# A change to a kernel

A Trainium2 kernel in raw Bass. Each change is traced through the code before it is run; then its result is given, and at the end why.

## The inputs

From the reference program:

~~~python
D_MODEL = 1024
BATCH = 1
SEQ = 256
DEPTH = 2
GRID_W = 64
NA_HEADS = 8
NA_HEAD_DIM = 64
NA_WIDTH = NA_HEADS * NA_HEAD_DIM
NA_KR_MAX = 8
NA_KW = 16
HY_WIDTH = 512
HY_SHORT = 3
HY_POS_BANDS = 16
HY_POS_DIM = 1 + 2 * HY_POS_BANDS
HY_FFN_HIDDEN = 64
HY_DECAY_TARGET = 1e-2
HY_FAST_PCT = 0.3
HY_SLOW_PCT = 1.5
HY_FILTER_SCALE = 0.03
N_BRANCHES = 2
IN_WIDTH = 3 * NA_WIDTH + 3 * HY_WIDTH + N_BRANCHES * D_MODEL
PEER_HEADS = 8
PEER_NKEYS = 128
PEER_N = PEER_NKEYS * PEER_NKEYS
PEER_DKEY = 256
PEER_TOPK = 16
PEER_CHUNK = 128
EPS = 1e-6
kernel_name = "hybrid_na_hyena_peer_encoder"
_drawn_inputs = setup_inputs
def setup_inputs(seed: int = 0) -> dict:
    key = jax.random.key(seed)
    ks = iter(jax.random.split(key, 32))
    def nrm(shape, scale):
        return jax.random.normal(next(ks), shape, jnp.float32) * scale
    return {
        "x": nrm((BATCH, SEQ, D_MODEL), 1.0),
        "norm1_g": 1.0 + nrm((DEPTH, D_MODEL), 0.02),
        "w_in": nrm((DEPTH, D_MODEL, IN_WIDTH), D_MODEL ** -0.5),
        "gate_b": nrm((DEPTH, N_BRANCHES, D_MODEL), 0.02),
        "na_q_g": 1.0 + nrm((DEPTH, NA_HEAD_DIM), 0.02),
        "na_k_g": 1.0 + nrm((DEPTH, NA_HEAD_DIM), 0.02),
        "na_rpb": nrm((DEPTH, NA_HEADS, 2 * NA_KR_MAX - 1, 2 * NA_KW - 1), 0.02),
        "hy_conv_w": nrm((DEPTH, HY_SHORT, 3 * HY_WIDTH), HY_SHORT ** -0.5),
        "hy_conv_b": nrm((DEPTH, 3 * HY_WIDTH), 0.02),
        "hy_w1": nrm((DEPTH, HY_POS_DIM, HY_FFN_HIDDEN), HY_POS_DIM ** -0.5),
        "hy_b1": nrm((DEPTH, HY_FFN_HIDDEN), 0.02),
        "hy_freq": 1.0 + nrm((DEPTH, HY_FFN_HIDDEN), 0.02),
        "hy_w2": nrm((DEPTH, HY_FFN_HIDDEN, HY_FFN_HIDDEN), HY_FFN_HIDDEN ** -0.5),
        "hy_b2": nrm((DEPTH, HY_FFN_HIDDEN), 0.02),
        "hy_w3": nrm((DEPTH, HY_FFN_HIDDEN, 2 * HY_WIDTH), HY_FILTER_SCALE * HY_FFN_HIDDEN ** -0.5),
        "hy_bias": nrm((DEPTH, HY_WIDTH), 1.0),
        "w_up_na": nrm((DEPTH, NA_WIDTH, D_MODEL), NA_WIDTH ** -0.5),
        "w_up_hy": nrm((DEPTH, HY_WIDTH, D_MODEL), HY_WIDTH ** -0.5),
        "w_out": nrm((DEPTH, D_MODEL, D_MODEL), D_MODEL ** -0.5),
        "norm2_g": 1.0 + nrm((DEPTH, D_MODEL), 0.02),
        "peer_wq": nrm((DEPTH, D_MODEL, PEER_HEADS * PEER_DKEY), D_MODEL ** -0.5),
        "peer_subkeys": nrm((DEPTH, PEER_HEADS, 2, PEER_NKEYS, PEER_DKEY // 2), (PEER_DKEY // 2) ** -0.5),
        "peer_u": nrm((DEPTH, PEER_N, D_MODEL), D_MODEL ** -0.5),
        "peer_v": nrm((DEPTH, PEER_N, D_MODEL), D_MODEL ** -0.5),
    }
def setup_inputs(seed=0):
    import zlib
    import numpy as np
    out = dict(_drawn_inputs(seed))
    spreads = {}
    factors = {'gate_b': 8.0,
     'na_q_g': 8.0,
     'na_k_g': 8.0,
     'na_rpb': 8.0,
     'hy_b1': 8.0,
     'hy_freq': 8.0,
     'hy_b2': 8.0,
     'norm2_g': 8.0,
     'peer_wq': 2.918,
     'peer_subkeys': 2.918,
     'peer_u': 3.248,
     'peer_v': 2.905}
    for name, (base, spread) in spreads.items():
        noise = np.random.default_rng([zlib.crc32(name.encode()), seed]).standard_normal(out[name].shape)
        drawn = base * np.exp(spread * noise) if base else spread * noise
        out[name] = __import__('jax').numpy.asarray(drawn.astype(out[name].dtype))
    for name, factor in factors.items():
        out[name] = (out[name] * factor).astype(out[name].dtype)
    return out
~~~

## The kernel

This version passes the check below. Parts that the changes do not touch are left out, as marked.

~~~python
import math
from contextlib import ExitStack
import numpy as np
import concourse.bass as bass
from concourse import mybir
from concourse.alu_op_type import AluOpType as ALU
P = 128
D = 1024
S = 256
DEPTH = 2
GRID_W = 64
ROWS = S // GRID_W
NH = 8
HD = 64
KR_MAX = 8
KW = 16
HW = 512
BANDS = 16
POS = 1 + 2 * BANDS
FFN = 64
PH = 8
NK = 128
TOPK = 16
EPS = 1e-6
KT = D // P
TT = S // P
RING = 4
HT = D // 2
T_QK, T_V, T_HY, T_GATE = 0, 8, 12, 24
T_UP, T_OUT, T_WQ, T_U = 40, 48, 56, 72
T_VT = T_U + NK
TILES = T_VT + NK
GROUPS = TILES // RING
AHEAD = 2
SORTED = 52
ROUTED = 60
FULL, SHORT = 3, 4
CANDS = FULL * TOPK + (TOPK - FULL) * SHORT
ONES = 8
LOW_AT = 80
PACE = 233
TOK = 4
# ... lines 43 to 50 stand in the diff
WARM = 20
F32 = mybir.dt.float32
BF16 = mybir.dt.bfloat16
F32R = mybir.dt.float32r
U32 = mybir.dt.uint32
ACT = mybir.ActivationFunctionType
AX = mybir.AxisListType.X
POOL_TILES = T_VT
LOWEST = -3.0e38
MAGIC = 1.5 * 2.0 ** 23
TWO_PI_HI = 6.28125
TWO_PI_LO = 2.0 * math.pi - TWO_PI_HI
PI_BELOW = 3.1415925
class Signal:
    def __init__(self, sem, per_layer):
        self.sem, self.per_layer = sem, per_layer
    def at(self, layer, count):
        return layer * self.per_layer + count
def encoder_kernel(nc, x_in, stream, subkeys, cols, ffn_cols, w1_in, w2_in, w3_in, skip_in, rpb_in,
                   pos_in, dft_in, decay_in, spread_in, mask_in, mats_in, iota_in, out):
    ctx = ExitStack()
    with ctx:
        def sb(name, shape, dt=F32):
            return ctx.enter_context(nc.sbuf_tensor(name, shape, dt))
        def sem(name):
            return ctx.enter_context(nc.semaphore(name))
        def sig(name, per_layer):
            return Signal(sem(name), per_layer)
        arena_at = (nc.sbuf_base + 31) // 32 * 32
        arena = sb("arena", [P, NK * S])
        ring = sb("ring", [P, RING, D])
        xT = sb("xT", [P, KT, S])
        act_parts = sb("act_parts", [P, 2, KT, S], F32R)
        act_hi, act_lo = act_parts[:, 0, :, :], act_parts[:, 1, :, :]
        w_hi = sb("w_hi", [P, 2 * AHEAD, HT], F32R)
        w_lo = sb("w_lo", [P, 2 * AHEAD, HT], F32R)
        e_hi = sb("e_hi", [P, AHEAD, S], F32R)
        e_lo = sb("e_lo", [P, AHEAD, S], F32R)
        mats = sb("mats", [P, 3, P])
        iota = sb("iota", [P, P])
        iota_k = sb("iota_k", [P, TOPK])
        eps_col = sb("eps_col", [P, 1])
        iota_t = sb("iota_t", [P, NK, 2], BF16)
        cols_sb = sb("cols_sb", [P, DEPTH, N_COLS])
        half_gate_b = sb("half_gate_b", [P, DEPTH, 16])
        v_rms = sb("v_rms", [P, 3, TT])
        norm_tmp = sb("norm_tmp", [P, 3, S])
        soft = sb("soft", [P, 2, 3, TT])
        slotT = sb("slotT", [P, 5, S], BF16)
        table_dummy = sb("table_dummy", [P, 1])
        token_col = sb("token_col", [P, 1])
        place_u = sb("place_u", [P, PH * TOPK], U32)
        weight_u = sb("weight_u", [P, PH * TOPK])
        weights_out = nc.dram_tensor("weights_out", (NK * NK * S, 1), F32, kind="Internal").ap()
# ... lines 105 to 108 left out
        bank = [ctx.enter_context(nc.psum_tensor(f"bank{i}", [P, 512], F32)) for i in range(8)]
# ... lines 110 to 143 left out
        h1, h2, arg, turns = part(61, P), part(62, P), part(63, P), part(64, P)
# ... lines 145 to 170 left out
        pick = part(112, PH * TOPK, TOPK)
        top_s = part(120, 2 * PH, TOPK)
        top_i = part(121, 2 * PH, TOPK, dt=U32)
        top_if = part(122, PH, 2, TOPK)
        place_f = part(123, PH * TOPK)
        best_i = part(123.5, PH, TOPK, dt=U32)
        rank = part(124, 2, PH * TOPK, dt=U32)
        rank_f = part(125, 2, PH * TOPK)
        best_all = part(126, TT, PH * TOPK)
        expd = part(127, TT, PH * TOPK)
# ... lines 181 to 185 left out
        iota_ps = bank[4][:, NK:NK + TOPK]
        index_ps = bank[4][:, S:2 * S].rearrange("p (h s k) -> p h s k", s=2, k=TOPK)
        second_ps = bank[5][:, 0:PH * TOPK].rearrange("p (h k) -> p h k", k=TOPK)
# ... lines 189 to 212 left out
        lo_ready = [sig(f"lo_ready{half}", TILES) for half in range(2)]
# ... lines 214 to 285 left out
        places_made = sem("places_made")
        spread_out = sem("spread_out")
# ... lines 288 to 306 left out
        def _(sp):
            def load(n, slot):
                sp.dma_start(ring[:, slot, :], stream[bass.ds(n, 1), :, :].rearrange("a p n -> (a p) n")
                             ).then_inc(ring_full[slot].sem, 16)
            def refill(turn, slot):
                for half in range(2):
                    sp.wait_ge(lo_ready[half].sem, turn * RING + (slot + 1 - RING))
                load(turn * RING + slot, slot)
            def layer_loads(l):
# ... lines 316 to 328 left out
                def taps(slot):
                    if slot == 0:
                        small(taps_in, spread, spread_in)
                    elif slot == 1:
                        small(taps_in, w3, w3_in[at].rearrange("a p b n -> (a p) b n"))
                    elif slot == 3:
                        small(taps_in, skip[0:1, :], skip_in[at, :])
                        small(taps_in, decay[:, :, :], decay_in)
                for slot in range(RING):
                    refill(l * GROUPS + 1, slot)
                    taps(slot)
                for r in range(ROWS):
                    for slot in (2 * (r % 2), 2 * (r % 2) + 1):
                        refill(l * GROUPS + 2 + r // 2, slot)
                        if slot % 2 == 0:
                            offsets(r)
                small(tables_in, mask, mask_in)
                for slot in range(RING):
                    refill(l * GROUPS + 4, slot)
                    if slot % 2 == 0:
                        two = slice(slot, slot + 2)
                        small(tables_in, dft[:, two, :, :], dft_in[:, two, :, :])
                with sp.Fori(l * GROUPS + 5, (l + 1) * GROUPS) as turn:
                    for slot in range(RING):
                        refill(turn, slot)
            def load_x(b):
                two = slice(2 * b, 2 * b + 2)
                sp.dma_start(xT[:, two, :], x_in[:, two, :]).then_inc(x_loaded[b], 16)
            def load_half(tile, half):
                columns = slice(half * HT, (half + 1) * HT)
                sp.dma_start(ring[:, tile, columns], stream[tile:tile + 1, :, columns].rearrange("a p n -> (a p) n")
                             ).then_inc((head_loaded[tile], ring_full[tile].sem)[half], 16)
            load_half(0, 0)
            load_x(0)
            load_half(1, 0)
            load_x(1)
            load_x(2)
            load_half(0, 1)
            load_x(3)
            load_half(1, 1)
            sp.dma_start(iota[:, :], iota_in).then_inc(iota_in_sbuf, 16)
            sp.dma_start(mats[:, :, :], mats_in).then_inc(mats_loaded, 16)
            load(2, 2)
            load(3, 3)
            for l in range(DEPTH):
                layer_loads(l)
                if l + 1 < DEPTH:
                    for slot in range(RING):
                        refill((l + 1) * GROUPS, slot)
            for b in range(KT // 2):
                two = slice(2 * b, 2 * b + 2)
                sp.wait_ge(x_summed.sem, x_summed.at(DEPTH - 1, b + 1))
                sp.dma_start(out[:, two, :], xT[:, two, :]).then_inc(stored, 16)
            sp.wait_ge(stored, 16 * (KT // 2))
        def low_parts(eng, l, i, tile, halves=(0, 1)):
            for half in halves:
                eng.wait_ge(hi_ready.sem, hi_ready.at(l, i * (2 * RING) + (2 * tile + half + 1)))
                part_ = 2 * (tile % AHEAD) + half
                eng.tensor_tensor(w_lo[:, part_, :], ring[:, tile % RING, half * HT:(half + 1) * HT],
                                  w_hi[:, part_, :].bitcast(F32), ALU.subtract).then_inc(lo_ready[half].sem, 1)
        @block.gpsimd
        def _(pool):
            def low_half(l, tile, half, nr):
                pool.wait_ge(hi_ready.sem, hi_ready.at(l, nr))
                part_ = 2 * (tile % AHEAD) + half
                pool.tensor_tensor(w_lo[:, part_, :], ring[:, tile % RING, half * HT:(half + 1) * HT],
                                   w_hi[:, part_, :].bitcast(F32), ALU.subtract).then_inc(lo_ready[half].sem, 1)
            def pool_layer(l):
                if l:
                    pool.wait_ge(layer_chain, l)
                for half in range(2):
                    for tile in range(AHEAD):
# ... lines 401 to 419 stand in the diff
                        "p a t -> p (a t)"), e_hi[:, n % AHEAD, :].bitcast(F32), ALU.subtract
                        ).then_inc(e_lo_ready.sem, 1)
                expert_low(0, 0)
# ... lines 423 to 439 stand in the diff
            def high_wait(l, i, tile):
                slot = ring_full[tile % RING]
                act.wait_ge(slot.sem, slot.at(l, i * 16 + 16 * (tile // RING + 1)))
                if tile >= AHEAD:
                    act.wait_ge(tile_done.sem, tile_done.at(l, i * RING + (tile + 1 - AHEAD)))
            def high_half(tile, half):
                nc.scalar.activation(w_hi[:, 2 * (tile % AHEAD) + half, :],
                                     ring[:, tile % RING, half * HT:(half + 1) * HT], ACT.Copy
                                     ).then_inc(hi_ready.sem, 1)
            def high_parts(l, i, tile):
                high_wait(l, i, tile)
                for half in range(2):
                    high_half(tile, half)
            act.dma_start(cols_sb[:, :, :], cols).then_inc(cols_in, 16)
            def act_layer(l):
                n_split = [0]
                col = cols_sb[:, l, :]
                def split_next():
                    n = n_split[0]
                    n_split[0] += 1
                    high_parts(l, 0, n)
                def link(ins):
                    steps[0] += 1
                    ins.then_inc(act_chain, 1)
                    act.wait_ge(act_chain, steps[0])
                def root(tmp, src, n, done):
                    nc.scalar.activation(tmp[0:n, 0, :], src, ACT.Sqrt, bias=eps_col[0:n, :]).then_inc(done, 1)
                def load_table(function):
                    nc.scalar.activation(table_dummy[:, :], eps_col[:, :], function)
                def tile_wait(tile):
                    assert n_split[0] == tile + AHEAD
                    split_next()
                def copy_tile(tile, m, dst):
                    tile_wait(tile)
                    nc.scalar.activation(dst, bank[m % 4][:, 0:S], ACT.Copy).then_inc(tile_copied.sem, 1)
                def raw_high(n, k, src):
                    gain = (C_G1, C_G2)[n - 1]
                    nc.scalar.activation(raw_hi[n][:, k, :], src, ACT.Copy,
                                         scale=col[:, gain + k:gain + k + 1]).then_inc(raw_hi_ready.sem, 1)
                def x_pair(b):
                    if l:
                        return delta[b][:, :]
                    return xT[:, 2 * b:2 * b + 2, :].rearrange("p a t -> p (a t)")
                def raw_high_pair(b):
                    if l:
                        act.wait_ge(x_summed.sem, x_summed.at(l - 1, b + 1))
                    else:
                        act.wait_ge(x_loaded[b], 16)
# ... lines 488 to 512 left out
                def first_half(tile):
                    slot = ring_full[tile]
                    if l:
                        act.wait_ge(slot.sem, slot.at(l, 16))
# ... lines 517 to 523 left out
                def second_half(tile):
                    if not l:
                        slot = ring_full[tile]
                        act.wait_ge(slot.sem, slot.at(l, 16))
# ... lines 528 to 530 left out
                def next_halves(tile, between):
                    slot = ring_full[tile]
                    act.wait_ge(slot.sem, slot.at(l, 16))
# ... lines 534 to 683 left out
                def query_low(w, s, first=False):
                    act.wait_ge(tile_done.sem, tile_done.at(l, w * RING + (T_WQ + s + 1)))
                    if not first:
# ... lines 687 to 701 left out
                with act.Fori(2, (T_U - T_WQ) // RING) as w:
# ... lines 703 to 710 left out
                def first_low(i, n):
                    act.wait_ge(tile_done.sem, tile_done.at(l, i * RING + (T_U + n + 1)))
                    nc.scalar.activation(first_lo[:, n % RING, :], bank[n % 4][:, S:2 * S], ACT.Copy
                                         ).then_inc(first_lo_ready.sem, 1)
                def gelu(i, n):
                    act.wait_ge(first_sum.sem, first_sum.at(l, i * RING + (n + 1)))
                    nc.scalar.activation(experts[:, bass.ds(i * RING + n, 1), :].rearrange("p a t -> p (a t)"),
                                         bank[n % 4][:, 0:S], ACT.Gelu_apprx_tanh).then_inc(gelu_done.sem, 1)
                def gelus(first, count):
                    with act.Fori(0, count // RING) as i:
                        for s in range(RING):
                            first_low(i, first + s)
                            high_parts(l, i, T_U + first + s + AHEAD)
                            gelu(i, first + s - 2)
                def expert_high(i, n):
                    nc.scalar.activation(e_hi[:, n % AHEAD, :], experts[:, bass.ds(i * RING + n, 1), :].rearrange(
                        "p a t -> p (a t)"), ACT.Copy).then_inc(e_hi_ready.sem, 1)
                def late_gelu(i, n, to=fresh):
                    act.wait_ge(tile_done.sem, tile_done.at(l, i * RING + (T_U + ROUTED + n + 1)))
                    nc.scalar.activation(u_lo[:, n % 2, :], bank[n % 2][:, S:2 * S], ACT.Copy
                                         ).then_inc(u_lo_ready.sem, 1)
                    high_parts(l, i, T_U + ROUTED + n + AHEAD)
# ... lines 733 to 738 left out
                for n in range(RING):
                    first_low(0, n)
                    high_parts(l, 0, T_U + n + AHEAD)
# ... lines 742 to 744 left out
                for n in range(SORTED - 2 * RING, SORTED):
                    first_low(0, n)
                    high_parts(l, 0, T_U + n + AHEAD)
# ... lines 748 to 761 left out
                with act.Fori(0, TGROUPS // RING) as i:
# ... lines 763 to 770 left out
                def v_parts(i, n):
                    act.wait_ge(tile_done.sem, tile_done.at(l, i * RING + (T_VT + n + 1)))
                    expert_high(i, n + AHEAD)
                    high_parts(l, i, T_VT + n + AHEAD)
# ... lines 775 to 778 left out
                with act.Fori(0, NK // RING - 2) as i:
# ... lines 780 to 803 left out
        def _(dve):
# ... lines 805 to 808 left out
            def dve_layer(l):
# ... lines 810 to 814 left out
                def refine(tmp, src, t, y, n):
                    y0 = tmp[0:n, 1, :]
                    link(V.reciprocal(y0, tmp[0:n, 0, :]))
                    link(V.scalar_tensor_tensor(t, src, EPS, y0, ALU.add, ALU.mult))
                    link(V.scalar_tensor_tensor(t, t, -0.5, y0, ALU.mult, ALU.mult))
                    return V.scalar_tensor_tensor(y, t, 1.5, y0, ALU.add, ALU.mult)
# ... lines 821 to 825 left out
                def add_squares(nr, total, squares):
# ... lines 827 to 829 left out
                    else:
                        dve.wait_ge(sq_used.sem, sq_used.at(l, nr))
                        ins = V.tensor_tensor(total, total, squares, ALU.add)
# ... lines 833 to 873 left out
                def sine_argument(n, b):
                    dve.wait_ge(ffn_done.sem, ffn_done.at(l, n))
                    link(V.tensor_scalar(arg, bank[5][:, 0:P], ffn_col[:, b:b + 1], ffn_col[:, 1:2],
                                         ALU.add, ALU.mult))
                    link(V.tensor_scalar(turns, arg, 1.0 / (2.0 * math.pi), MAGIC, ALU.mult, ALU.add))
                    link(V.tensor_scalar(turns, turns, MAGIC, None, ALU.subtract))
                    link(V.scalar_tensor_tensor(arg, turns, -TWO_PI_HI, arg, ALU.mult, ALU.add))
                    link(V.scalar_tensor_tensor(arg, turns, -TWO_PI_LO, arg, ALU.mult, ALU.add))
# ... lines 882 to 888 left out
                def add_delta(b, dst):
                    dve.wait_ge(delta_done.sem, delta_done.at(l - 1, b + 1))
                    V.tensor_tensor(dst, delta[b][:, :], x_pair(b), ALU.add).then_inc(x_summed.sem, 1)
# ... lines 892 to 921 left out
                V.tensor_tensor(norm_tmp[:, 1, :], norm_tmp[:, 0, :], norm_tmp[:, 1, :], ALU.add
# ... lines 923 to 927 left out
                link(V.scalar_tensor_tensor(v_tmp_ps, v_ms_ps, EPS, v_rms[:, 1, :], ALU.add, ALU.mult))
                link(V.scalar_tensor_tensor(v_tmp_ps, v_tmp_ps, -0.5, v_rms[:, 1, :], ALU.mult, ALU.mult))
                V.scalar_tensor_tensor(v_rms[:, 2, :], v_tmp_ps, 1.5, v_rms[:, 1, :], ALU.add, ALU.mult
# ... lines 931 to 939 left out
                if l == 0:
                    dve.wait_ge(iota_in_sbuf, 16)
                    V.tensor_copy(iota_k[:, :], iota[:, 0:TOPK])
# ... lines 943 to 958 left out
                V.tensor_tensor(w3_sd[:, 0, :], w3[:, 0, :], w3[:, 1, :], ALU.add)
# ... lines 960 to 963 left out
                for n in range(4):
# ... lines 965 to 967 left out
                    if n == 0:
                        link(ins)
                        ins = V.tensor_tensor(filters[0:1, 0, 0, :], filters[0:1, 0, 0, :],
                                              skip[0:1, :], ALU.add)
# ... lines 972 to 975 left out
                for h in range(NH):
                    ins = V.tensor_tensor(bias[:, h, :, :], bias[:, h, :, :],
                                          mask_ps.unsqueeze(1).to_broadcast([P, TT, S]), ALU.add)
                ins.then_inc(bias_ready.sem, 1)
                dve.wait_ge(bias_ready.sem, bias_ready.at(l, 1))
                for ri in range(2):
# ... lines 982 to 984 left out
                    V.tensor_tensor(spectrum[:, ri, 0, :], even, odd, ALU.add)
                    first, second = (odd, even) if ri else (even, odd)
                    V.tensor_tensor(spectrum[:, ri, 1, :], first, second, ALU.subtract).then_inc(spec_ready.sem, 1)
                def conv(n):
                    dve.wait_ge(tile_copied.sem, tile_copied.at(l, 8 + n + 1))
                    w = C_CW + 3 * n
                    link(V.tensor_scalar(u[:, n, :], u_pad[:, n, 1:S + 1], col[:, w + 1:w + 2],
                                         col[:, C_CB + n:C_CB + n + 1], ALU.mult, ALU.add))
                    link(V.scalar_tensor_tensor(u[:, n, :], u_pad[:, n, 0:S], col[:, w:w + 1], u[:, n, :],
                                                ALU.mult, ALU.add))
                    link(V.scalar_tensor_tensor(u[:, n, :], u_pad[:, n, 2:S + 2], col[:, w + 2:w + 3], u[:, n, :],
                                                ALU.mult, ALU.add))
                def head_scores(h):
                    dve.wait_ge(scores_done.sem, scores_done.at(l, h + 1))
                    link(V.scalar_tensor_tensor(scores[:, h % 2, :, :].rearrange("p a t -> p (a t)"),
                                                bank[4 + h % 2][:, :], HD ** -0.5,
                                                bias[:, h, :, :].rearrange("p a t -> p (a t)"),
                                                ALU.mult, ALU.add))
# ... lines 1003 to 1038 left out
                def mixed_halves(ri):
                    dve.wait_ge(z_even_kept.sem, z_even_kept.at(l, ri + 1))
                    dve.wait_ge(zf_done.sem, zf_done.at(l, 2 * ri + 2))
                    first, second = bank[4 + 2 * ri][:, :], bank[5 + 2 * ri][:, :]
                    link(V.tensor_tensor(first, z_even[:, ri, :], second, ALU.add))
# ... lines 1044 to 1052 left out
                def times_spectrum(f, re_out, im_out):
# ... lines 1054 to 1057 left out
                    link(V.tensor_tensor(im_out, prod[:, f, 1, :], im, ALU.add))
                def fold_spectrum():
                    for ri in range(2):
                        first, second = prod[:, 0, ri, :], bank[5 + 2 * ri][:, :]
                        V.tensor_tensor(spec_y[:, ri, ri, :], first, second, ALU.add)
                        ins = V.tensor_tensor(spec_y[:, ri, 1 - ri, :], first, second, ALU.subtract)
# ... lines 1064 to 1073 left out
                def gated_attention(m):
                    up_product(m)
                    V.scalar_tensor_tensor(merged[:, m, :], gates[:, m, :], 1.0, bank[m % 4][:, 0:S],
                                           ALU.add, ALU.mult).then_inc(up_used.sem, 1)
                def gated_sum(m):
                    up_product(8 + m)
                    top = bank[m % 4][:, S:2 * S]
                    link(V.scalar_tensor_tensor(top, gates[:, 8 + m, :], 1.0, bank[m % 4][:, 0:S],
                                                ALU.add, ALU.mult))
                    V.tensor_tensor(top, top, merged[:, m, :], ALU.add).then_inc(merged_sum.sem, 1)
# ... lines 1084 to 1124 left out
                for m in range(8):
                    dve.wait_ge(tile_done.sem, tile_done.at(l, T_OUT + m + 1))
                    mid = bank[4 + m % 4][:, 0:S]
                    V.scalar_tensor_tensor(mid, mid, 0.5, xT[:, m, :], ALU.mult, ALU.add
# ... lines 1129 to 1134 left out
                def add_query(w, s):
                    dve.wait_ge(q_lo_ready.sem, q_lo_ready.at(l, w * RING + (s + 1)))
                    q_ps = bank[s % 4][:, 0:S]
                    V.tensor_tensor(q_ps, q_ps, q_lo[:, s % 2, :], ALU.add).then_inc(q_sum.sem, 1)
                def scale_queries(w, s):
                    add_query(w, s)
                    dve.wait_ge(q_sum.sem, q_sum.at(l, w * RING + (s + 1)))
                    V.tensor_tensor(q2T[:, bass.ds(w * RING + s, 1), :].rearrange("p a t -> p (a t)"),
# ... lines 1143 to 1147 left out
                with dve.Fori(2, (T_U - T_WQ) // RING) as w:
# ... lines 1149 to 1152 left out
                def sum_first():
# ... lines 1154 to 1157 left out
                    V.tensor_tensor(u_ps, u_ps, first_lo[:, n % RING, :], ALU.add).then_inc(first_sum.sem, 1)
# ... lines 1159 to 1164 left out
                for tt in range(TT):
# ... lines 1166 to 1180 left out
                    for a0, a1, n, at in ((0, FULL, TOPK, 0), (FULL, TOPK, SHORT, FULL * TOPK)):
                        grid = [P, PH, a1 - a0, n]
                        link(V.tensor_tensor(cand[:, :, at:at + (a1 - a0) * n].rearrange("p h (a b) -> p h a b", b=n),
                                             sides[:, :, 0, a0:a1].unsqueeze(3).to_broadcast(grid),
                                             second_ps[:, :, 0:n].unsqueeze(2).to_broadcast(grid), ALU.add))
                    worked(150, before_exp)
                    for h in range(PH):
                        c, rest = cand[:, h, :], cand_rest[:, h, :]
                        b0, b1 = (best_all[:, tt, h * TOPK + 8 * j:h * TOPK + 8 * j + 8] for j in range(2))
                        link(V.max(b0, c))
                        V.max_index(best_i[:, h, 0:8], b0, c)
                        link(V.match_replace(rest, b0, c, LOWEST))
                        link(V.max(b1, rest))
                        link(V.max_index(best_i[:, h, 8:16], b1, rest))
                        worked(145, before_exp)
                    flat_i = best_i[:, :, :].rearrange("p h k -> p (h k)")
                    V.tensor_scalar(rank[:, 0, :], flat_i, 4, None, ALU.logical_shift_right)
                    link(V.tensor_scalar(rank[:, 1, :], flat_i, 2, None, ALU.logical_shift_right))
                    V.tensor_copy(place_f[:, :], flat_i)
                    link(V.tensor_copy(rank_f[:, :, :], rank[:, :, :]))
                    first_of, second_of = rank_f[:, 0, :], rank_f[:, 1, :]
                    short_at = float(FULL * TOPK - FULL * SHORT)
                    link(V.scalar_tensor_tensor(first_of, second_of, -short_at / SHORT, first_of, ALU.add, ALU.max))
                    link(V.tensor_scalar(second_of_ps, first_of, -float(SHORT), -short_at, ALU.mult, ALU.add))
                    link(V.scalar_tensor_tensor(second_of_ps, first_of, -float(TOPK), second_of_ps,
                                                ALU.mult, ALU.max))
                    link(V.tensor_tensor(second_of, second_of_ps, place_f[:, :], ALU.add))
                    link(V.tensor_copy(index_ps.rearrange("p h s k -> p (h s) k"), top_i[:, :, :]))
                    worked(450, before_exp)
                    wide = [P, PH, TOPK, TOPK]
                    for side in range(2):
                        shape3 = [P, PH * TOPK, TOPK]
                        link(V.tensor_tensor(pick[:, :, :], rank_f[:, side, :].unsqueeze(2).to_broadcast(shape3),
                                             iota_ps.unsqueeze(1).to_broadcast(shape3), ALU.is_equal))
                        worked(232, before_exp)
                        pick4 = pick[:, :, :].rearrange("p (h k) a -> p h k a", h=PH)
                        link(V.tensor_tensor(pick4, pick4,
                                             index_ps[:, :, side, :].unsqueeze(2).to_broadcast(wide), ALU.mult))
                        worked(232, before_exp)
                        link(V.tensor_reduce(slots[:, tt, side, :], pick[:, :, :], AX, ALU.add))
                        worked(232, before_exp)
                best_v = best_all[:, :, :].rearrange("p t (h k) -> p (t h) k", k=TOPK)
                expd_v = expd[:, :, :].rearrange("p t (h k) -> p (t h) k", k=TOPK)
                shape = [P, TT * PH, TOPK]
                V.tensor_tensor(expd_v, best_v, best_v[:, :, 0:1].to_broadcast(shape), ALU.subtract
                                ).then_inc(best_ready.sem, 1)
                while summed[0] < before_exp + 1:
                    sum_first()
                pending[0] = 0
                dve.wait_ge(expd_ready.sem, expd_ready.at(l, 1))
                den = top_if[:, :, :, :].rearrange("p a b c -> p (a b c)")
                link(V.tensor_reduce(den[:, 0:16], expd_v, AX, ALU.add))
                link(V.reciprocal(den[:, 16:32], den[:, 0:16]))
                for tt in range(TT):
                    ins = V.tensor_tensor(slots[:, tt, 2, :].rearrange("p (h k) -> p h k", k=TOPK),
                                          expd[:, tt, :].rearrange("p (h k) -> p h k", k=TOPK),
                                          den[:, 16 + 8 * tt:24 + 8 * tt].unsqueeze(2).to_broadcast([P, PH, TOPK]),
                                          ALU.mult)
                ins.then_inc(slots_ready.sem, 1)
# ... lines 1240 to 1247 stand in the diff
                                                ALU.mult, ALU.add))
                    link(V.tensor_scalar(flat, flat, float(S), token_col[:, 0:1], ALU.mult, ALU.add))
                    V.tensor_copy(weight_u[:, :], slots[:, 0, 2, :])
                    V.tensor_copy(place_u[:, :], flat).then_inc(places_made, 1)
                def ones(j0, j1, at_most):
                    link(V.memset(experts[:, j0:j1, :], 1.0))
                    worked(27 * (j1 - j0), at_most)
                for j0 in range(ROUTED, LOW_AT, ONES):
                    ones(j0, min(j0 + ONES, LOW_AT), SORTED)
                while summed[0] < SORTED:
                    sum_first()
                pending[0] = 0
                for tt in range(TT):
                    dve.wait_ge(slotT_done.sem, slotT_done.at(l, tt + 1))
                    cols_ = slice(tt * P, (tt + 1) * P)
                    src = bank[6 + tt][:, 0:3 * P].rearrange("p (c t) -> p c t", c=3)
                    rest = bank[6 + tt][:, 3 * P:4 * P]
                    link(V.tensor_copy(slotT[:, 0:3, cols_], src))
                    link(V.tensor_tensor(rest, src[:, 2, :], slotT[:, 2, cols_], ALU.subtract))
                    link(V.tensor_copy(slotT[:, 3, cols_], rest))
                    link(V.tensor_tensor(rest, rest, slotT[:, 3, cols_], ALU.subtract))
                    ins = V.tensor_copy(slotT[:, 4, cols_], rest)
                    link(ins)
                    worked(220, ROUTED)
                link(V.tensor_scalar(weight_ps.bitcast(U32), slotT[:, 2:5, :].rearrange("p c t -> p (c t)").bitcast(U32),
                                     0, None, ALU.bitwise_or))
                V.drain().then_inc(route_done.sem, 1)
                if l:
                    spread_places()
                worked(80, ROUTED)
                for j0 in range(LOW_AT + RING, NK, ONES):
                    ones(j0, min(j0 + ONES, NK), ROUTED)
                def one_hots(i, n):
                    def pair_tokens(c, a, count):
                        return slotT[:, c, bass.ds(i * (RING * TOK) + (n * TOK + 2 * a), count)]
                    def over_keys(c):
                        return pair_tokens(c, 0, TOK).rearrange("p (a t) -> p a t", t=2).unsqueeze(2).to_broadcast(
                            [P, PAIRS, NK, 2])
                    def pair_weights(a):
                        words = weight_ps.rearrange("p (c w) -> p c w", c=3)
                        return words[:, :, bass.ds(i * (RING * PAIRS) + (n * PAIRS + a), 1)].bitcast(BF16)
                    keys = keys_ps.bitcast(BF16).rearrange("p (k t) -> p k t", t=2).unsqueeze(1).to_broadcast(
                        [P, PAIRS, NK, 2])
                    if n:
                        dve.wait_ge(onehot_ready.sem, onehot_ready.at(l, i * RING + n))
                    V.tensor_tensor(onehot_j[:, :, :, :], keys, over_keys(1), ALU.is_equal
                                    ).then_inc(onehot_j_made.sem, 1)
                    V.tensor_tensor(onehot_i[:, n % 2, :, :, :], keys, over_keys(0), ALU.is_equal)
# ... lines 1296 to 1300 left out
                                              pair_weights(a).unsqueeze(2).to_broadcast(wide), ALU.mult)
                    ins.then_inc(onehot_ready.sem, 1)
                def weight_experts(i, n):
                    dve.wait_ge(g_done.sem, g_done.at(l, i * RING + (n + 1)))
                    dve.wait_ge(late_stored.sem, late_stored.at(l, i * RING + (n - n % 2 + 1)))
                    tokens = bass.ds(i * (RING * TOK) + n * TOK, TOK)
                    w = experts[:, :, tokens]
                    V.tensor_tensor(w, w, bank[2 + n % 2][:, :].rearrange("p (t j) -> p j t", t=TOK),
                                    ALU.mult).then_inc(g_used.sem, 1)
                def add_parts(i, n):
                    dve.wait_ge(u_lo_ready.sem, u_lo_ready.at(l, i * RING + (n + 1)))
                    u_ps = bank[n % 2][:, 0:S]
                    V.tensor_tensor(u_ps, u_ps, u_lo[:, n % 2, :], ALU.add).then_inc(u_sum.sem, 1)
                def store_late(i, n, source=fresh):
                    dve.wait_ge(gelu_done.sem, gelu_done.at(l, i * RING + (ROUTED + n + 1)))
                    w = experts[:, bass.ds(i * RING + (ROUTED + n), 1), :].rearrange("p a t -> p (a t)")
                    V.tensor_tensor(w, w, source[n % 2], ALU.mult).then_inc(late_stored.sem, 1)
                def two_groups(i, n, more):
                    weight_experts(i, n)
                    weight_experts(i, n + 1)
                    dve.wait_ge(g_used.sem, g_used.at(l, i * RING + (n + 2)))
                    store_late(i, n + 1)
                    if more:
                        one_hots(i, n + 2)
                    add_parts(i, n + 2)
                    if more:
                        one_hots(i, n + 3)
                    store_late(i, n + 2)
                    add_parts(i, n + 3)
                one_hots(0, 0)
                worked(170, ROUTED)
                one_hots(0, 1)
                while summed[0] < ROUTED:
                    sum_first()
                dve.wait_ge(first_sum.sem, first_sum.at(l, ROUTED))
                link(V.memset(experts[:, LOW_AT:LOW_AT + RING, :], 1.0))
                dve.wait_ge(gelu_done.sem, gelu_done.at(l, ROUTED))
                add_parts(0, 0)
                store_late(0, 0)
                add_parts(0, 1)
                with dve.Fori(0, TGROUPS // RING - 1) as i:
                    for n in (0, 2):
                        two_groups(i, n, True)
                two_groups(0, TGROUPS - 4, True)
                two_groups(0, TGROUPS - 2, False)
                store_late(0, LATE - 3)
                for n in range(LATE - AHEAD, LATE):
                    add_parts(0, n)
                    if n == LATE - AHEAD:
# ... lines 1350 to 1360 stand in the diff
        @block.tensor
        def _(pe):
            T = nc.tensor
            def pe_layer(l):
                def parts_ready(i, tile, half):
                    pe.wait_ge(lo_ready[half].sem, lo_ready[half].at(l, i * RING + (tile + 1)))
                def weights(part_, tile, k):
                    return part_[:, 2 * (tile % AHEAD) + k // 4, (k % 4) * P:(k % 4 + 1) * P]
                def product(out_, tile, j, k, start, stop, parts=(act_hi, act_lo)):
                    hi, lo = parts
                    T.matmul(out_, weights(w_hi, tile, j), hi[:, k, :], start=start, stop=False,
                             skip_group_check=True)
                    T.matmul(out_, weights(w_hi, tile, j), lo[:, k, :], start=False, stop=False,
                             skip_group_check=True)
                    return T.matmul(out_, weights(w_lo, tile, j), hi[:, k, :], start=False, stop=stop,
                                    skip_group_check=True)
                def raw_parts(n):
                    return raw_hi[n], raw_lo[n]
                def contract(out_, i, tile, wait=None, parts=(act_hi, act_lo)):
                    for k in range(KT):
                        if k % 4 == 0:
                            parts_ready(i, tile, k // 4)
                        if wait is not None:
                            wait(k)
                        ins = product(out_, tile, k, k, k == 0, k == KT - 1, parts)
                    return ins
                def wide_tile(out_, i, tile, both, wait=None):
                    for k in range(KT):
                        if k % 4 == 0:
                            parts_ready(i, tile, k // 4)
                        if wait is not None:
                            wait(k)
                        T.matmul(out_[:, 0:2 * S], weights(w_hi, tile, k), both[:, :, k, :],
                                 start=(k == 0), stop=False, skip_group_check=True)
                        ins = T.matmul(out_[:, 0:S], weights(w_lo, tile, k), both[:, 0, k, :],
                                       start=False, stop=(k == KT - 1), skip_group_check=True)
                    ins.then_inc(tile_done.sem, 1)
                def trunk_part(n):
                    def wait(k):
                        pe.wait_ge(raw_ready.sem, raw_ready.at(l, (n - 1) * KT + k + 1))
                    return wait
                def project(tile, m, wait=None, parts=(act_hi, act_lo)):
                    if m >= 4:
                        pe.wait_ge(tile_copied.sem, tile_copied.at(l, m - 3))
                    contract(bank[m % 4][:, 0:S], 0, tile, wait=wait, parts=parts).then_inc(tile_done.sem, 1)
                def mean_square(n):
                    pe.wait_ge(sum_ready.sem, sum_ready.at(l, n))
                    if n == 1:
# ... lines 1409 to 1570 left out
                def up(n, wait=None):
                    for j in (0, 1):
# ... lines 1573 to 1578 left out
                        for k in range(4):
                            if wait is not None:
                                wait(k)
                            first, parts = (0, (attn_hi, attn_lo)) if n < 4 else (4, (act_hi, act_lo))
                            ins = product(bank[m % 4][:, 0:S], T_UP + n, 4 * j + k, first + k, k == 0, k == 3,
# ... lines 1584 to 1621 left out
                with pe.Fori(1, (T_U - T_WQ) // RING) as w:
# ... lines 1623 to 1637 left out
                def u_tile(i, s, first):
                    if first + s >= 4:
                        pe.wait_ge(gelu_done.sem, gelu_done.at(l, i * RING + (first + s - 3)))
                    wide_tile(bank[s % 4], i, T_U + first + s, both_acts)
                def late_tile(i, n):
                    pe.wait_ge(gelu_done.sem, gelu_done.at(l, i * RING + (ROUTED + n - (3 if n < AHEAD else 1))))
                    wide_tile(bank[n % 2], i, T_U + ROUTED + n, both_acts)
# ... lines 1645 to 1651 left out
                def v_tile(i, n):
                    first = i is None and n == 0
                    i = 0 if i is None else i
                    pe.wait_ge(e_lo_ready.sem, e_lo_ready.at(l, i * RING + (n + 1)))
                    for half in range(2):
                        parts_ready(i, T_VT + n, half)
                        if first and half:
                            pe.wait_ge(late_stored.sem, late_stored.at(l, LATE - AHEAD))
                        ins = v_half(n, half, first, False)
# ... lines 1661 to 1664 left out
                with pe.Fori(0, SORTED // RING - 1) as i:
# ... lines 1666 to 1672 left out
                with pe.Fori(0, (ROUTED - SORTED) // RING) as i:
# ... lines 1674 to 1678 left out
                with pe.Fori(0, TGROUPS // RING) as i:
# ... lines 1680 to 1689 left out
                with pe.Fori(0, NK // RING - 2) as i:
# ... lines 1691 to 1698 left out
            def v_half(n, half, first, last):
                part_ = 2 * (n % AHEAD) + half
                for tt in range(TT):
                    tokens = slice(tt * P, (tt + 1) * P)
                    for w_, e_ in ((w_hi, e_hi), (w_lo, e_hi), (w_hi, e_lo)):
                        ins = T.matmul(bank[4 + 2 * half + tt][:, :], e_[:, n % AHEAD, tokens], w_[:, part_, :],
                                       start=first and w_ is w_hi and e_ is e_hi, stop=last and e_ is e_lo,
# ... lines 1706 to 1709 left out
            def v_last(l, n, half):
                if half == 0:
                    pe.wait_ge(e_lo_ready.sem, e_lo_ready.at(l, n + 1))
                pe.wait_ge(lo_ready[half].sem, lo_ready[half].at(l, T_VT + n + 1))
# ... lines 1714 to 1750 left out
def constants():
# ... lines 1752 to 1755 left out
    pos = np.concatenate([t, np.cos(f * w), -np.sin(f * w)], axis=-1).astype(f32)
# ... lines 1757 to 1777 left out
    mats = np.stack([np.eye(P), np.full((P, P), 1.0 / D), heads], axis=1).astype(f32)
# ... lines 1779 to 1790 left out
    up = [by_tiles(w[l]).reshape(4, 2, P, HW).transpose(0, 2, 1, 3).reshape(4, P, D) for w in (w_up_na, w_up_hy)]
# ... lines 1792 to 1796 left out
def kernel(**inputs):
# ... lines 1798 to 1806 left out
    def twice(v):
        return np.concatenate([v, v], axis=1)
    gate_b = a["gate_b"].reshape(DEPTH, 2 * D)
    taps = a["hy_conv_w"].reshape(DEPTH, 3, 12, P).transpose(0, 3, 2, 1).reshape(DEPTH, P, 36)
    cols = np.concatenate([
        column(a["norm1_g"]), column(a["norm2_g"]), column(gate_b),
        np.tile(a["na_q_g"], (1, 2))[:, :, None], np.tile(a["na_k_g"], (1, 2))[:, :, None],
        taps, column(a["hy_conv_b"])], axis=2)
# ... lines 1815 to 1818 left out
    rpb = np.stack([rpb[:, :, :, ROWS - 1 - r:2 * ROWS - 1 - r] for r in range(ROWS)], axis=1)
    arrays = {
        "x_in": a["x"][0].T.reshape(KT, P, S).transpose(1, 0, 2),
        "stream": np.concatenate(tiles, axis=0),
        "subkeys": a["peer_subkeys"].reshape(DEPTH, 2 * PH, NK, P).transpose(0, 3, 1, 2),
        "cols": cols.transpose(1, 0, 2),
        "ffn_cols": twice(np.stack([a["hy_b1"], a["hy_freq"], a["hy_b2"]], axis=2)),
# ... lines 1826 to 1837 left out
~~~

## The check

Each version is built for the chip and then run in the instruction-level simulator with its race detector on. The run must end, and the outputs must be finite and agree with the reference within bounds. A version can fail by a data race, a semaphore race, a deadlock, NaN or inf, wrong values, a read of memory that it has not written, or a refusal by the build. The simulator fills memory that was never written with NaN and refuses most reads of bytes that still belong to an earlier tile.

## Change 1, to the kernel above

~~~diff
--- before.py
+++ after.py
@@ -43,8 +43,7 @@
 PAIRS = TOK // 2
 TGROUPS = S // TOK
 LATE = NK - ROUTED
-SPREAD_AT = 92
-SPREAD_TILES = 32
+SPREAD_AT, SPREAD_END = 40, 76
 C_G1, C_G2, C_GB, C_QG, C_KG, C_CW, C_CB = 0, 8, 16, 32, 33, 34, 70
 N_COLS = 82
 QUAD = P // 4
@@ -401,19 +400,9 @@
                         low_half(l, tile, half, AHEAD * half + tile + 1)
                 for tile in range(AHEAD, RING):
                     low_parts(pool, l, 0, tile)
-                first_turns = POOL_TILES // RING if l == 0 else (T_U + SPREAD_AT) // RING
-                with pool.Fori(1, first_turns) as i:
+                with pool.Fori(1, POOL_TILES // RING) as i:
                     for s in range(RING):
                         low_parts(pool, l, i, s)
-                if l:
-                    pool.wait_ge(places_made, 1)
-                    for n in range(T_U + SPREAD_AT, POOL_TILES):
-                        low_parts(pool, l, 0, n)
-                        if n % 2 == 0:
-                            slot = (n - T_U - SPREAD_AT) // 2
-                            pool.indirect_dma_start(
-                                weights_out, bass.IndirectOffsetOnAxis(ap=place_u[:, slot:slot + 1], axis=0),
-                                weight_u[:, slot:slot + 1], None).then_inc(spread_out, 16)
                 def expert_low(i, n):
                     pool.wait_ge(e_hi_ready.sem, e_hi_ready.at(l, i * RING + (n + 1)))
                     pool.tensor_tensor(e_lo[:, n % AHEAD, :], experts[:, bass.ds(i * RING + n, 1), :].rearrange(
@@ -423,17 +412,29 @@
                 expert_low(0, 1)
                 low_parts(pool, l, 0, T_VT, [1])
                 low_parts(pool, l, 0, T_VT + 1, [1])
-                def v_low(i, n):
-                    expert_low(i, n + AHEAD)
-                    low_parts(pool, l, i, T_VT + n + AHEAD, [1])
-                with pool.Fori(0, NK // RING - 1) as i:
-                    for s in range(RING):
-                        v_low(i, s)
+                def expert_lows(first, turns):
+                    with pool.Fori(0, turns) as i:
+                        for s in range(RING):
+                            expert_low(i, first + s)
+                def spread_slot(slot, add):
+                    pool.indirect_dma_start(
+                        weights_out, bass.IndirectOffsetOnAxis(ap=place_u[:, slot:slot + 1], axis=0),
+                        weight_u[:, slot:slot + 1], None, compute_op=ALU.add if add else ALU.bypass
+                        ).then_inc(spread_out, 16)
+                if l == 0:
+                    expert_lows(AHEAD, NK // RING - 1)
+                else:
+                    expert_lows(AHEAD, SPREAD_AT // RING)
+                    pool.wait_ge(places_made, 1)
+                    for n in range(SPREAD_AT, SPREAD_END):
+                        expert_low(0, n + AHEAD)
+                        spread_slot(n - SPREAD_AT, n % 2)
+                    expert_lows(SPREAD_END + AHEAD, (NK - SPREAD_END) // RING - 1)
                 for n in range(NK - RING, NK - AHEAD):
-                    v_low(0, n)
+                    expert_low(0, n + AHEAD)
             for l in range(DEPTH):
                 pool_layer(l)
-            pool.wait_ge(spread_out, 16 * ((NK - SPREAD_AT) // 2))
+            pool.wait_ge(spread_out, 16 * (SPREAD_END - SPREAD_AT))
         @block.scalar
         def _(act):
             steps = [0]
@@ -1240,8 +1241,8 @@
                 dve.wait_ge(slots_ready.sem, slots_ready.at(l, 1))
                 worked(250, SORTED)
                 def spread_places():
+                    rest_ps = bank[6][:, 3 * P:4 * P]
                     flat = top_if[:, :, :, :].rearrange("p a b c -> p (a b c)")[:, 0:PH * TOPK]
-                    rest_ps = bank[6][:, 3 * P:4 * P]
                     link(V.tensor_tensor(rest_ps, identity, iota[:, :], ALU.mult))
                     link(V.tensor_reduce(token_col[:, :], rest_ps, AX, ALU.add))
                     link(V.scalar_tensor_tensor(flat, slots[:, 0, 1, :], float(NK), slots[:, 0, 0, :],
@@ -1350,11 +1351,12 @@
                         dve.wait_ge(lo_ready[0].sem, lo_ready[0].at(l, POOL_TILES))
                     low_parts(V, l, 0, POOL_TILES + n - (LATE - AHEAD), [0])
                     store_late(0, n, last_fresh)
+                dve.wait_ge(lo_ready[1].sem, lo_ready[1].at(l, T_VT + AHEAD))
                 with dve.Fori(0, NK // RING - 1) as i:
                     for s in range(RING):
-                        low_parts(V, l, i, T_VT + s + AHEAD, [0])
+                        low_parts(V, l, i, T_VT + s + AHEAD)
                 for n in range(TILES - RING + AHEAD, TILES):
-                    low_parts(V, l, 0, n, [0])
+                    low_parts(V, l, 0, n)
                 V.drain().then_inc(layer_chain, 1)
             for l in range(DEPTH + 1):
                 dve_layer(l)
~~~

### Trace

1. Hunks in order.
   - Constants: `SPREAD_AT, SPREAD_END = 40, 76` replace 92 and 32.
   - Pool: tiles 4..199 run in one `Fori` for both layers, and the old scatter block with its `places_made` wait goes.
   - Pool: `v_low` is split, so Pool keeps `expert_low` (`e_lo`, `e_lo_ready`) and drops half 1 of the value tiles (`w_lo`, `lo_ready[1]`).
   - Pool: the scatters sit among expert tiles 42..77, and odd ones use `compute_op=ALU.add` into `weights_out`. The final wait becomes 16 * 36.
   - Vector: two definitions swap places.
   - Vector: a wait on `lo_ready[1]` is added, and `low_parts` covers both halves from tile 202 on.

2. Do the Pool loops still cover every tile? `POOL_TILES` = T_VT = 72 + 128 = 200. `Fori(1, 50)` covers tiles 4..199, which in layer 1 is the old 4..163 plus 164..199. After it come `expert_low(0, 0)`, `expert_low(0, 1)` and half 1 of tiles 200 and 201, giving `lo_ready[1]` a count of 202. Coverage is complete.

3. Do the expert indices cover 128?
   - Layer 0: `expert_lows(2, 31)` gives 2..125, and the tail `n + AHEAD` for n = 124, 125 gives 126, 127.
   - Layer 1: `expert_lows(2, 10)` gives 2..41, the scatter loop n = 40..75 gives 42..77, `expert_lows(78, 12)` gives 78..125, then 126 and 127.
   - The wait is `i * RING + (n + 1)`: for first = 78, i = 0, s = 0 it is 79, and for i = 11, s = 3 it is 126. Parity `n % AHEAD` survives because 78 and 4i are even. No gap or repeat appears.

4. Can `e_lo` be overwritten while TensorE reads it, now that Pool no longer waits on `hi_ready` for these tiles? `v_parts` waits `T_VT + n + 1` on `tile_done` before `expert_high(i, n + AHEAD)`. Its `e_hi_ready` increment is what `expert_low` for n + 2 waits on. So `e_lo` slot n % 2 is rewritten only after product n has completed. The dropped wait was not the one guarding this buffer.

5. Does `lo_ready[1]` have two unordered incrementers? Pool raises it to 202 and Vector from 203. The added `dve.wait_ge(lo_ready[1].sem, lo_ready[1].at(l, T_VT + AHEAD))` requires at(l, 202) before Vector's first increment there. Half 0 has the same handover: Vector starts at tile 200 after the wait at 200. In the next layer Pool begins behind `pool.wait_ge(layer_chain, l)`, raised by `V.drain()` after Vector's last `low_parts`. Increments and waits stay ordered.

6. Do Vector's tiles match? `Fori(0, 31)` gives 202..325 and `range(326, 328)` the last two. Each half waits `hi_ready` at 2 * tile + half + 1: tile 202 needs 405 and 406. Up to tile 326 ScalarE's `high_wait` takes `tile_done` for tile - 2 first, so `w_lo` parts are free. The operands are full-partition SBUF tensors, so the start quadrants agree. SP's refill waits on both halves by count and does not care who raised them.

7. Can the added wait deadlock? Vector waits for Pool's half 1 of tiles 200 and 201, which follow `expert_low(0, 0)` and `(0, 1)`. Those need ScalarE's early expert copies. Vector has issued every `store_late` by then, and the omitted ScalarE preamble shows no new need. In layer 1 Pool waits `places_made` >= 1 after expert 41, and `spread_places()` increments it during routing, long before. Pool's stall cannot hold Vector in a cycle.

8. Do the scatters read written columns? Slots are 0..35, inside the 128 columns of `place_u` and `weight_u`, both written before `places_made`. `place_u` is the second copy and carries the increment; the `weight_u` copy is issued just before it on Vector. That neighbour pair is unaltered. Increments total 36 * 16 = 576, matching the last wait. Swapping `rest_ps` and `flat` changes no instruction.

9. Is an accumulating scatter legal here? It is issued from GpSimd; the Trainium skill's page on DMA reserves accumulate during DMA for SWDGE. Both sides are fp32. The token term makes indices unique within one DMA, so the repeated-index warning does not apply.

10. What does the add read? n = 40 is slot 0 with `bypass`; n = 41 is slot 1 with `add`. A place is (key0 * 128 + key1) * 256 + token. For one token, slots 0 and 1 are the best two candidates of head 0, which are different experts, so slot 1's 128 addresses are disjoint from slot 0's. `weights_out` is `kind="Internal"`, NK * NK * S rows, and the only printed writers are these scatters. The old scatter passed `None` with no compute operation and only wrote. The diff adds no zeroing. Lines 105 to 108 and other gaps are unseen, but no earlier code needed the tensor cleared. So the first add reads destination rows nothing printed has written: NaN fill plus a weight.

11. Are the adds ordered with the neighbouring scatters? There is no wait on `spread_out` between slots. The Trainium skill's DMA page says an accumulate reads its destination and writes later with nothing holding the bytes, and that one queue does not order two DMAs. Two heads of one token may pick the same expert, so slots 16 apart or more can touch one place. That depends on data and timing. It is a second, weaker fault.

12. Does the NaN reach `out`? No printed line reads `weights_out`, so the output arithmetic stays right. The fault shows only if the simulator checks the accumulate's destination read.

13. The handover of half 1 and the expert tiles closes. The fault that holds on every schedule is slot 1's accumulate over never-written DRAM; the unordered read-modify-write ranks below it. The forecast is a read of unwritten memory, with real doubt because the result is never consumed.

Verdict before the run: it reads memory that it has not written, or goes out of bounds (chance of passing: 38 in 100).

### Result

The version failed with a data race.

~~~text
RaceCondition: Single-core race (core 0)
READ(weights_out) without proper synchronization with prior op WRITE(weights_out) that updates spread_out to 16, but this READ only waited on spread_out >= 0. Both are SDMA packets (numbered per (queue, engine) ring, over the whole run, in the order their producers registered them): prior is packet #0 on SWDGE queue 0 (qPoolDynamic) engine 3; current is packet #21 on SWDGE queue 0 (qPoolDynamic) engine 3: same ring (engine 3), but no packet from #0 up to (not including) #21 carries DMB, and a bit on the later packet itself orders nothing before it. Remedy: DMB on the earlier packet (or one bet [cut]
Prior Instruction I-567 :  PL DMACopy out=[dt.float32@weights_out_set:[[1, 4194304], [1, 1]]] in=[dt.float32@weight_u_set:[[128, 128], [1, 1]], dt.uint32@place_u_set:[[128, 128], [1, 1]], R[Pool_last_index_565]] queue=qPoolDynamic mode=Copy oob_is_err=True cce_op=AluOpType.bypass single_packet=False ant_dge_precooked=False  update:S[spread_out]+=16
Current Instruction I-672 :  PL DMACopy out=[dt.float32@weights_out_set:[[1, 4194304], [1, 1]]] in=[dt.float32@weight_u_set+21:[[128, 128], [1, 1]], dt.uint32@place_u_set+21:[[128, 128], [1, 1]], R[Pool_last_index_670]] queue=qPoolDynamic mode=Copy oob_is_err=True cce_op=AluOpType.add single_packet=False ant_dge_precooked=False  update:S[spread_out]+=16
~~~

## Trying a fix

Step 11 found it. The prior is slot 0's bypass `WRITE`; the current is slot 21's add `READ`, `weight_u_set+21`, with `spread_out >= 0`. The message is cut in its remedy. Even slots' writes can collide too, so `spread_slot` must wait for every earlier slot, whichever operation it uses.

~~~diff
--- before.py
+++ after.py
@@ -418,4 +418,6 @@
                             expert_low(i, first + s)
                 def spread_slot(slot, add):
+                    if slot:
+                        pool.wait_ge(spread_out, 16 * slot)
                     pool.indirect_dma_start(
                         weights_out, bass.IndirectOffsetOnAxis(ap=place_u[:, slot:slot + 1], axis=0),
~~~

Slot s waits for 16 * s, exactly the increments of slots 0 to s - 1, so all earlier reads and writes of `weights_out` have landed and no later increment can fill the count. The last wait stays 576. The DMAs depend on no other engine, so no cycle arises. The open risk is the add's read of never-written rows, though slot 1 probably already made one before slot 21 was stopped. Chance of passing: 80 in 100.

The patched version passed the check.

The pass confirms that the waits order the reported pair; the patched version was not run on a chip. "must wait for every earlier slot" asks too much: slots of one head name different places, so waits before slots 16 and 32 suffice. The patch gives up the overlap of scatters within a head. Unless a left-out line clears the rows that the adds read, they still need clearing, and even slots of later heads still overwrite what an earlier head put at a shared place.

## Why change 1 failed

The Trainium skill's page on DMA decides the case: a later DMA through the same queue and engine can read before an earlier write has landed, and the completion semaphore's full total gives the order. Before the change, no wait stood between the scatters either, but only slots 16 and 17 lay beyond head 0.

On a chip the page says a write landing between an accumulate's read and write is lost, so `weights_out` can be wrong, though no printed line carries it to `out`.

The trace in hindsight. Step 13 is the wrong turn: it ranked "a read of unwritten memory" first, though step 11 had the mechanism, "There is no wait on `spread_out` between slots". Step 10 found that slot 1 adds into rows nothing printed has written, step 12 left open whether the simulator checks that read, and the verdict took it that it does. The patched version still adds into rows that no printed line clears, and it passed, so that second fault, if no left-out line clears them, remains there without stopping the check.

Step 11 called the race weaker because it "depends on data and timing". Between two such scatters the race detector needs a shared place and no ordering, not an unlucky schedule. With eight heads choosing for the same 128 tokens and slots 0 to 35 spanning three heads, the printed loop showed adds and writes that could meet with no wait.

Its "slots 16 apart or more" is also too narrow: slots 15 and 16 belong to different heads and are one apart. Step 10's formula swaps the two keys, since the code multiplies `slots[:, 0, 1, :]` by `float(NK)`; which places are distinct does not change.

To carry over. When a scatter becomes an accumulating DMA, check which other DMAs, before or after it, can name the same destination, and between any two that can, make the later one wait for the earlier one's full semaphore total; sharing one queue is no substitute for that wait.
